# A change to a kernel

A Trainium2 kernel in raw Bass. Each change is traced through the code before it is run; then its result is given, and at the end why.

## The inputs

From the reference program:

~~~python
D_MODEL = 1024
BATCH = 1
SEQ = 1024
DEPTH = 1
DEC_BATCH = 8
DEC_SEQ = 4
PAST_LEN = 8192
PAGE_SIZE = 128
CONV_WIDTH = D_MODEL
CONV_K = 3
GDN_HEADS = 8
GDN_DK = 128
GDN_DV = 128
GDN_CONV_K = 4
GDN_CHUNK = 64
GDN_QK = GDN_HEADS * GDN_DK
GDN_V = GDN_HEADS * GDN_DV
GDN_CONV_CH = 2 * GDN_QK + GDN_V
MEM_TOKENS = 256
MEM_HEADS = 4
MEM_HEAD_DIM = D_MODEL // MEM_HEADS
MEM_Q = MEM_HEADS * MEM_HEAD_DIM
PEER_HEADS = 8
PEER_N_KEYS = 128
PEER_N_EXPERTS = PEER_N_KEYS * PEER_N_KEYS
PEER_D_KEY = 256
PEER_D_HALF = PEER_D_KEY // 2
PEER_TOPK = 16
PEER_BLOCK = 256
N_BRANCHES = 3
EPS = 1e-6
SPLITS = (CONV_WIDTH, CONV_WIDTH, CONV_WIDTH,
          GDN_QK, GDN_QK, GDN_V, GDN_V, GDN_HEADS, GDN_HEADS,
          MEM_Q, N_BRANCHES * D_MODEL)
IN_COLS = 3 * CONV_WIDTH + 2 * GDN_QK + 2 * GDN_V + 2 * GDN_HEADS + MEM_Q + N_BRANCHES * D_MODEL
kernel_name = 'hybrid_conv_gdn_mem_peer_step'
~~~

The reference program's inputs, by name, type and shape:

~~~text
x_prompt: float32 [1, 1024, 1024]
x_sample: float32 [8, 4, 1024]
mem_prompt: float32 [1, 256, 1024]
cache_mem_k: float32 [1, 8, 256, 4, 256]
cache_mem_v: float32 [1, 8, 256, 4, 256]
state_conv: float32 [1, 8, 2, 1024]
state_gdn_conv: float32 [1, 8, 3, 3072]
state_gdn: float32 [1, 8, 8, 128, 128]
norm_mix_g: float32 [1, 1024]
w_in: float32 [1, 1024, 11280]
conv_w: float32 [1, 3, 1024]
gdn_conv_w: float32 [1, 4, 3072]
gdn_a_log: float32 [1, 8]
gdn_dt_bias: float32 [1, 8]
gdn_norm_g: float32 [1, 128]
mem_norm_g: float32 [1, 1024]
w_mem_kv: float32 [1, 1024, 2048]
w_br_conv: float32 [1, 1024, 1024]
w_br_gdn: float32 [1, 1024, 1024]
w_br_mem: float32 [1, 1024, 1024]
w_out: float32 [1, 1024, 1024]
norm_ffn_g: float32 [1, 1024]
peer_w_q: float32 [1, 1024, 2048]
peer_sub_keys: float32 [1, 2, 8, 128, 128]
peer_u: float32 [1, 16384, 1024]
peer_v: float32 [1, 16384, 1024]
final_norm_g: float32 [1024]
~~~

## The kernel

This version passes the check below. Parts that the changes do not touch are left out, as marked.

~~~python
import math
from contextlib import ExitStack
import concourse.bass as bass
from concourse import mybir
P = 128
F32 = mybir.dt.float32
F32R = mybir.dt.float32r
I32 = mybir.dt.int32
U32 = mybir.dt.uint32
ALU = mybir.AluOpType
ACT = mybir.ActivationFunctionType
X = mybir.AxisListType.X
ds = bass.ds
D = 1024
KT = D // P
TP = 1024
NB, TS = 8, 4
NS = NB * TS
N = TP + NS
NCH = 3
CH = N // NCH
NT = 9
# ... lines 23 to 26 left out
MH = 4
# ... lines 28 to 34 left out
A_GAIN = A_TAP + CK
A_ROWS = A_GAIN + 4
MIX, FFN, FINAL, MEM = range(4)
# ... lines 38 to 41 left out
def chunk(c):
    return slice(c * CH, (c + 1) * CH)
class Weights:
    def __init__(self, nc, ctx, name, slots_of=None):
        def sem(n):
            return nc.alloc_semaphore(f"{name}_{n}")
        if slots_of:
            self.raw, self.high, self.low = slots_of.raw, slots_of.high, slots_of.low
        else:
            self.allocate(nc, ctx, name)
        self.landed = [sem("landed0"), sem("landed1")]
        self.high_made = sem("high_made")
        self.low_made = sem("low_made")
        self.product_done = sem("product_done")
        self.passed = sem("passed")
    def allocate(self, nc, ctx, name):
        self.raw = ctx.enter_context(nc.sbuf_tensor(name + "_raw", [P, 2, KT, P], F32))
        self.high = [ctx.enter_context(nc.sbuf_tensor(f"{name}_high{s}", [P, KT, P], F32R)) for s in range(2)]
        self.low = [ctx.enter_context(nc.sbuf_tensor(f"{name}_low{s}", [P, KT, P], F32R)) for s in range(2)]
def load_weights(sp, wt, dram, column, w, s, first=False):
# ... lines 62 to 66 left out
def cut_weights(pool, wt, s, turn, w, first=False):
# ... lines 68 to 75 left out
def multiply(pe, wt, high, low, banks, s, rows=P, cut=None):
    for n in range(NCH):
        for kk in range(KT):
# ... lines 79 to 86 left out
class Steps:
    def __init__(self, eng, sem, base=0):
        self.eng, self.sem, self.base, self.n = eng, sem, base, 0
# ... lines 90 to 102 left out
def start_up(nc, k, io, tmp, xT, high, low, wt, w_ab, w_ab_high, w_ab_low, kT, v_rows, mem_flat):
# ... lines 104 to 111 left out
    with ExitStack() as ctx:
        def sb(name, shape):
            return ctx.enter_context(nc.sbuf_tensor("su_" + name, shape, F32))
        def sem(name):
            return nc.alloc_semaphore("su_" + name)
# ... lines 117 to 121 left out
        sq = sb("sq", [P, 3, CH])
        root, rinv = sb("root", [P, CH]), sb("rinv", [P, CH])
# ... lines 124 to 132 left out
        squared, summed, rooted, inverted = sem("squared"), sem("summed"), sem("rooted"), sem("inverted")
        mem_normed, normed, high_made, low_made = sem("mem_normed"), sem("normed"), sem("high_made"), sem("low_made")
# ... lines 135 to 377 left out
        def _(dve):
# ... lines 379 to 392 left out
            def scale(n, c):
# ... lines 394 to 396 left out
                gain = k["chan_a"][:, c, A_GAIN + MIX:A_GAIN + MIX + 1]
# ... lines 398 to 415 left out
            for c in range(KT):
                gain = k["chan_a"][:, c, A_GAIN + MEM:A_GAIN + MEM + 1]
# ... lines 418 to 456 left out
def project_in(nc, k, io, tmp, high, low, wt, w_ab_high, w_ab_low):
# ... lines 458 to 463 left out
    with ExitStack() as ctx:
        def sb(name, shape, dt=F32):
            return ctx.enter_context(nc.sbuf_tensor(name, shape, dt))
        def sem(name):
            return nc.alloc_semaphore(name)
        ps = ctx.enter_context(nc.psum_tensor("p_in", [P, 2, 4, 512], F32))
# ... lines 470 to 603 left out
        def _(dve):
# ... lines 605 to 613 left out
            bias = k["dt_bias"][:, :].unsqueeze(1).broadcast_to([P, NT, H])
# ... lines 615 to 695 left out
SCALE = (D // MH) ** -0.5
# ... lines 697 to 700 left out
def attend(nc, k, io, tmp, kT, v_rows, q, qs, q_in, qs_in):
    tiles = TP // P
    R = MH * TS
    with ExitStack() as ctx:
        def sb(name, shape, dt=F32):
            return ctx.enter_context(nc.sbuf_tensor("at_" + name, shape, dt))
        def sem(name):
            return nc.alloc_semaphore("at_" + name)
        cache = sb("cache", [P, NB, MT, D])
        probs = sb("probs", [P, 2, MH, M])
        top, bias, total, inv = (sb(n, [P, 2, MH]) for n in ("top", "bias", "total", "inv"))
# ... lines 712 to 720 left out
        banks = ctx.enter_context(nc.psum_tensor("at_banks", [P, 8, 512], F32))
        cache_in = [sem(f"cache_in{b}") for b in range(NB)]
        stored = [sem("stored0"), sem("stored1")]
        scored, topped, biased, raised, inverted, normed, turned, kept, summed, out_kept = (
# ... lines 725 to 849 left out
        def _(act):
            def raise_scores(t):
# ... lines 852 to 855 left out
                for h in range(MH):
                    last = act.activation(probs[:, s, h, :], scores_of(t)[:, h, :], ACT.Exp, bias=bias[:, s, h:h + 1],
                                          scale=SCALE, accum_out=total[:, s, h:h + 1])
# ... lines 859 to 938 left out
HG = H // 2
# ... lines 940 to 944 left out
def gates_and_samples(nc, k, io, tmp, high, low, wt, w0, q, qs, q_in, qs_in):
# ... lines 946 to 951 left out
    with ExitStack() as ctx:
        def sb(name, shape, dt=F32):
            return ctx.enter_context(nc.sbuf_tensor("gs_" + name, shape, dt))
        def sem(name):
            return nc.alloc_semaphore("gs_" + name)
# ... lines 957 to 959 left out
        upto, after = sb("upto", [NS, NS]), sb("after", [NS, NS])
        level = sb("level", [NS, 2, NS])
        sq, root = sb("sq", [P, 2, H, NS]), sb("root", [P, 2, H, NS])
# ... lines 963 to 978 left out
        ps = ctx.enter_context(nc.psum_tensor("gs_ps", [P, 4, 512], F32))
# ... lines 980 to 983 left out
        squared, q_summed, rooted, inverted, normed = (sem(n) for n in ("squared", "q_summed", "rooted", "inverted", "normed"))
        cut, gates_made, summed, raised, weighed, beta_made = (
# ... lines 986 to 997 left out
        def wide(b, rows=slice(0, NS)):
# ... lines 999 to 1245 left out
            dve.tensor_tensor(after[:, :], k["after"][0:NS, 0:NS], k["same_seq"][:, :], ALU.mult).then_inc(cut, 1)
# ... lines 1247 to 1330 left out
def delta_prompt(nc, k, io, tmp, first, first_in, wt):
# ... lines 1332 to 1336 left out
    with ExitStack() as ctx:
        def sb(name, columns=P):
            return [ctx.enter_context(nc.sbuf_tensor(f"dp_{name}{g}", [P, HG, columns], F32)) for g in range(2)]
        def one(name, shape):
            return ctx.enter_context(nc.sbuf_tensor("dp_" + name, shape, F32))
        def sem(name):
            return nc.alloc_semaphore("dp_" + name)
# ... lines 1344 to 1356 left out
        v_in, k_out, read, v_new, o_state, o, o_sq = (
            sb(n) for n in ("v_in", "k_out", "read", "v_new", "o_state", "o", "o_sq"))
# ... lines 1359 to 1363 left out
        banks = ctx.enter_context(nc.psum_tensor("dp_ps", [P, 2, 4, HG, P], F32))
# ... lines 1365 to 1574 left out
        def _(act):
# ... lines 1576 to 1593 left out
            def make_norms(t, first=False):
# ... lines 1595 to 1599 left out
                act.activation(k_power[:, :], logs[:, 1, :], ACT.Exp, scale=-1.0).then_inc(m["norms_made"], 1)
            def invert_output(t, first=False):
# ... lines 1602 to 1604 left out
                act.activation(o_inv[:, :], o_log[:, :], ACT.Exp, scale=-0.5).then_inc(m["o_inverted"], 1)
# ... lines 1606 to 1699 left out
                pool.tensor_tensor(weight[g][:, :, :], over_heads(k["after"][:, :]), over_columns(of_group(beta_in, g)),
                                   ALU.mult).then_inc(m["beta_weighed"], 1)
# ... lines 1702 to 1914 left out
def multiply_by_rows(pe, wt, high, low, banks, s, cut=None, row_done=None):
    for kk in range(KT):
        if cut:
            pe.wait_ge(cut[0], cut[1] + kk + 1)
        for n in range(NCH):
            for a, b in ((wt.high[s], high), (wt.high[s], low), (wt.low[s], high)):
                last = pe.matmul(banks[:, n, 0:CH], a[:, kk, :], b[:, kk, chunk(n)],
                                 start=(kk == 0 and a is wt.high[s] and b is high),
                                 stop=(kk == KT - 1 and a is wt.low[s]))
        if kk == KT - 1:
# ... lines 1925 to 1931 stand in the diff
    with ExitStack() as ctx:
        def sb(name, shape, dt=F32):
# ... lines 1934 to 1940 stand in the diff
        w_raw = [wt.raw[:, 0, :, :], wt.raw[:, 1, :, :], sb("w_raw", [P, KT, P])[:, :, :]]
        w_high = wt.high + [sb("w_high", [P, KT, P], F32R)]
        w_low = wt.low + [sb("w_low", [P, KT, P], F32R)]
        merged = x2T
        root, rinv = gate[:, 0, chunk(0)], gate[:, 0, chunk(1)]
        sq = [gate[:, 1, chunk(n)] for n in range(NCH)]
        full = [part[:, j // NCH, chunk(j % NCH)] for j in range(2 * NCH)]
# ... lines 1948 to 1950 left out
        high_made, low_made, row_done, gated, merged_done, last_merged = (
            sem(n) for n in ("high_made", "low_made", "row_done", "gated", "merged_done", "last_merged"))
        weighed, w_raised = sem("weighed"), sem("w_raised")
        squared, summed, rooted, inverted, normed, h_high_made, h_low_made, x2_out = (
            sem(n) for n in ("squared", "summed", "rooted", "inverted", "normed", "h_high_made", "h_low_made", "x2_out"))
        block = ctx.enter_context(nc.Block())
        def unit(u):
            return u // KT, u % KT, W0 + u
        @block.sync
        def _(sp):
            def next_raw(st, c):
                sp.wait_ge(low_made, KT * st + c + 1)
                src = tmp[stages[st + 1][0]] if st < 2 else tmp["xT"]
                sp.dma_start(raw[:, ds(c, 1), :], src[:, ds(c, 1), :]).then_inc(raw_in, 16)
# ... lines 1965 to 1972 left out
            def store(n):
                sp.wait_ge(gated, W0 + KT * (n + 1))
                sp.dma_start(tmp["x2T"][:, :, chunk(n)], x2T[:, :, chunk(n)]).then_inc(x2_out, 16)
            for u in range(units):
# ... lines 1977 to 1979 left out
                else:
                    sp.wait_ge(wt.low_made, w - 2)
# ... lines 1982 to 1984 left out
            for u in range(2):
                sp.wait_ge(wt.low_made, W0 + units - 2 + u)
                load_weights(sp, wt_next, io["peer_w_q"], u * P, u, u, first=True)
            store(NCH - 1)
            sp.wait_ge(x2_out, 16 * NCH)
        @block.gpsimd
        def _(pool):
# ... lines 1992 to 1994 left out
            for u in range(2, units):
                _, _, w = unit(u)
                pool.wait_ge(w_raised, u - 1)
                pool.tensor_tensor(w_low[u % 3][:, :, :], w_raw[u % 3], w_high[u % 3][:, :, :].bitcast(F32),
                                   ALU.subtract).then_inc(wt.low_made, 1)
            for u in range(2):
                pool.wait_ge(wt.product_done, W0 + units - 2 + u)
                cut_weights(pool, wt_next, u, 0, u, first=True)
        @block.tensor
        def _(pe):
            def branch(st):
                for s in range(2):
                    w = st * KT + s
                    pe.wait_ge(wt.low_made, w + 1)
                    if st:
                        pe.wait_ge(gated, w - 1)
# ... lines 2011 to 2014 left out
                with pe.Fori(1, KT // 2 - 1) as i:
                    for s in range(2):
                        w = st * KT + 2 * i + s
                        pe.wait_ge(wt.low_made, w + 1)
                        pe.wait_ge(gated, w - 1)
                        multiply(pe, wt, high, low, ps[:, s, :, :], s)
                for s in range(2):
                    w = st * KT + KT - 2 + s
                    pe.wait_ge(wt.low_made, w + 1)
                    pe.wait_ge(gated, w - 1)
# ... lines 2025 to 2028 left out
            def rows(u, kks, cut=False):
                n, c, w = unit(u)
                for kk in kks:
                    if cut:
                        pe.wait_ge(low_made, W0 + kk + 1)
                    for a, b in ((w_high[u % 3], high), (w_high[u % 3], low), (w_low[u % 3], high)):
                        last = pe.matmul(ps[:, u % 2, n, 0:CH], a[:, kk, :], b[:, kk, chunk(n)],
                                         start=(kk == 0 and a is w_high[u % 3] and b is high),
                                         stop=(kk == KT - 1 and a is w_low[u % 3]))
                if KT - 1 in kks:
                    last.then_inc(wt.product_done, 1)
            def add_squares(u):
                n, c, w = unit(u)
# ... lines 2042 to 2048 stand in the diff
                pe.wait_ge(wt.low_made, W0 + u + 1)
                pe.wait_ge(gated, W0 + u - 1)
                rows(u, range(KT - 1), cut=True)
            for u in range(2):
                rows(u, [KT - 1], cut=True)
            for u in range(2, units):
                n, c, w = unit(u)
                pe.wait_ge(wt.low_made, w + 1)
                pe.wait_ge(gated, w - 1)
                if c == 0:
                    pe.wait_ge(low_made, W0 + KT + n)
                rows(u, range(KT))
# ... lines 2061 to 2066 stand in the diff
                for kk in range(KT):
                    if st == 0:
                        act.wait_ge(first_in[kk], 16)
                    else:
                        act.wait_ge(raw_in, 16 * KT * st)
# ... lines 2072 to 2075 left out
                    act.copy(high[:, kk, :], raw[:, kk, :]).then_inc(high_made, 1)
            def cut_merged():
# ... lines 2078 to 2081 left out
                act.wait_ge(wt.product_done, W0)
                for n in range(NCH):
                    act.wait_ge(last_merged, n + 1)
                    act.copy(high[:, KT - 1, chunk(n)], merged[:, KT - 1, chunk(n)]).then_inc(high_made, 1)
            def load_gates(st):
# ... lines 2087 to 2089 left out
                with act.Fori(1 if st == 0 else 0, KT // 2) as i:
                    for s in range(2):
                        w = st * KT + 2 * i + s
                        act.wait_ge(gated, w - 1)
# ... lines 2094 to 2099 left out
            def square(u):
                n, c, w = unit(u)
                act.wait_ge(gated, w + 1)
                if u >= 3:
                    act.wait_ge(summed, u - 2)
                act.activation(sq[u % 3], x2T[:, c, chunk(n)], ACT.Square).then_inc(squared, 1)
            def find_root(n):
# ... lines 2107 to 2113 stand in the diff
                    act.copy(high[:, c, chunk(n)], full[c % 6]).then_inc(h_high_made, 1)
            for st in range(3):
                cut(st)
                load_gates(st)
            cut_merged()
            raise_weights(2)
            for u in range(units):
                n, c, w = unit(u)
                if 1 <= u < units - 2:
# ... lines 2123 to 2128 left out
            find_root(NCH - 1)
            raise_h(NCH - 1, range(KT))
        @block.vector
        def _(dve):
            def cut(st, kks):
                for kk in kks:
                    dve.wait_ge(high_made, st * KT + kk + 1)
                    src = raw[:, kk, :] if st < 3 else merged[:, kk, :]
                    dve.tensor_tensor(low[:, kk, :], src, high[:, kk, :].bitcast(F32), ALU.subtract).then_inc(low_made, 1)
            def weigh(st, i, s):
# ... lines 2139 to 2145 left out
                last.then_inc(gated, 1)
                if st:
                    dve.wait_ge(gated, w + 1)
                    dve.tensor_tensor(merged[:, ds(c, 1), :], merged[:, ds(c, 1), :], part[:, s:s + 1, :], ALU.add).then_inc(merged_done, 1)
            def weigh_last():
                w = W0 - 1
                dve.wait_ge(wt.product_done, w + 1)
                dve.wait_ge(gate_in[1], 16 * (W0 // 2))
                for n in range(NCH):
                    dve.tensor_tensor(part[:, 1, chunk(n)], ps[:, 1, n, 0:CH], gate[:, 1, chunk(n)], ALU.mult).then_inc(weighed, 1)
                    dve.wait_ge(weighed, n + 1)
                    at = merged[:, KT - 1, chunk(n)]
                    dve.tensor_tensor(at, at, part[:, 1, chunk(n)], ALU.add).then_inc(last_merged, 1)
                dve.wait_ge(weighed, NCH)
                dve.sem_inc(gated, 1)
            def invert(n):
                dve.wait_ge(rooted, n + 1)
                if n:
                    dve.wait_ge(normed, KT * n)
                dve.reciprocal(rinv, root).then_inc(inverted, 1)
                dve.wait_ge(inverted, n + 1)
            def scale(n, cs):
                for c in cs:
                    j = KT * n + c
                    if j >= 6:
                        dve.wait_ge(h_low_made, KT * n + c - 5 if c >= 6 else KT * n)
                    dve.scalar_tensor_tensor(out=full[c % 6], in0=x2T[:, c, chunk(n)], scalar=gain[:, c, :], in1=rinv,
                                             op0=ALU.mult, op1=ALU.mult).then_inc(normed, 1)
            def cut_h(n, cs):
                for c in cs:
                    dve.wait_ge(h_high_made, KT * n + c + 1)
                    dve.tensor_tensor(low[:, c, chunk(n)], full[c % 6], high[:, c, chunk(n)].bitcast(F32), ALU.subtract).then_inc(h_low_made, 1)
# ... lines 2178 to 2189 left out
            for n in range(NCH):
                dve.wait_ge(high_made, W0 + KT + n)
                c = KT - 1
                dve.tensor_tensor(low[:, c, chunk(n)], merged[:, c, chunk(n)], high[:, c, chunk(n)].bitcast(F32), ALU.subtract).then_inc(low_made, 1)
            dve.wait_ge(raw_in, 16 * KT * 3)
            dve.wait_ge(low_made, W0 + KT + 2)
            for u in range(units):
                n, c, w = unit(u)
                dve.wait_ge(wt.product_done, w + 1)
                dve.tensor_tensor(x2T[:, c, chunk(n)], ps[:, u % 2, n, 0:CH], raw[:, c, chunk(n)], ALU.add).then_inc(gated, 1)
# ... lines 2200 to 2210 left out
            scale(n, range(6, KT))
# ... lines 2212 to 2216 left out
DC = 2
CD = ND // DC
# ... lines 2219 to 2229 left out
def part_of(n):
    return slice(n * CD, (n + 1) * CD)
def rounded(nc, ctx, name, shape):
    both = ctx.enter_context(nc.sbuf_tensor(name, shape, F32R))
# ... lines 2234 to 2240 stand in the diff
            return nc.alloc_semaphore("ea_" + name)
        self.u_raw = sb("u_raw", [P, 2, D])
# ... lines 2243 to 2249 stand in the diff
        self.stored = [sem("stored0"), sem("stored1")]
class Gathered:
    def __init__(self, nc, ctx, high_plain, low_plain):
        def sb(name, shape, dt=F32):
            return ctx.enter_context(nc.sbuf_tensor("gt_" + name, shape, dt))
        def columns(of, t):
            return of[:, :, t * P:(t + 1) * P]
        self.index = sb("index", [P, G, P], U32)
        self.gate = sb("gate", [P, G, P])
        self.h_row = [columns(high_plain, t) for t in range(G)]
        self.sum_row = [columns(low_plain, t) for t in range(G)]
        self.x2T = low_plain[:, :, 0:GT]
        self.act = high_plain[:, 0:G, SUMMED * P:(SUMMED + 1) * P]
def gather(pool, table, index, t, slot, row, landed):
    pool.indirect_dma_start(row, None, table, bass.IndirectOffsetOnAxis(ap=index[:, t, slot:slot + 1], axis=0)).then_inc(landed, 16)
def load_u(eng, acts, io, e, s, cut=None):
    if cut is not None:
# ... lines 2267 to 2270 left out
    load_u(eng, acts, io, e, s, cut=e - 1)
def act_chunk(pe, acts, high, low, e, s, n, first=False):
    if n == 0:
        pe.wait_ge(acts.uT_low_made, e + 1)
    if not first:
        pe.wait_ge(acts.chunk_kept, DC * e + n - 1)
    for c in range(KT):
        for a, b in ((acts.uT_high[s], high), (acts.uT_high[s], low), (acts.uT_low[s], high)):
            last = pe.matmul(acts.banks[:, n, 0:CD], a[:, c, :], b[:, c, dense(n)],
                             start=(c == 0 and a is acts.uT_high[s] and b is high),
                             stop=(c == KT - 1 and a is acts.uT_low[s]))
    last.then_inc(acts.chunk_done, 1)
def raise_u(act, acts, e, nth, s, first=False):
    act.wait_ge(acts.u_in[s], 16 * nth + 16)
    if not first:
        act.wait_ge(acts.chunk_done, DC * (e - 1))
    act.copy(acts.uT_high[s][:, :, :], acts.u_raw[:, s, :].rearrange("p (k c) -> p k c", c=P)).then_inc(acts.uT_high_made, 1)
def gelu_chunk(act, acts, tmp, e, nth, s, n, first=False):
    if n == 0 and not first:
        act.wait_ge(acts.stored[s], 16 * nth)
    act.wait_ge(acts.chunk_done, DC * e + n + 1)
    act.activation(acts.coef[:, s, part_of(n)], acts.banks[:, n, 0:CD], ACT.Gelu).then_inc(acts.chunk_kept, 1)
    if n == DC - 1:
        act.wait_ge(acts.chunk_kept, DC * e + n + 1)
        act.dma_start(tmp["acts"][ds(e, 1), :, :].rearrange("o p n -> p (o n)"), acts.coef[:, s, :]).then_inc(acts.stored[s], 16)
def cut_u(dve, acts, e, s):
# ... lines 2297 to 2303 stand in the diff
    with ExitStack() as ctx:
        def sb(name, shape, dt=F32):
# ... lines 2306 to 2313 stand in the diff
        score = [free[:, s * NT * P:(s + 1) * NT * P].rearrange("q (t c) -> q t c", t=NT) for s in range(2)]
        rest = free[:, 2 * NT * P:3 * NT * P].rearrange("q (t c) -> q t c", t=NT)
        rows = free[:, 3 * NT * P:6 * NT * P].rearrange("q (t n c) -> q t n c", t=NT, n=3)
        keys = free[:, 3 * NT * P:3 * NT * P + tiles * P].rearrange("q (h s c) -> q h s c", s=2, c=P)
        cand = free[:, 6 * NT * P:6 * NT * P + NT * PAIRS].rearrange("q (t c) -> q t c", t=NT)
# ... lines 2319 to 2330 left out
        is_rank = [picks[:, p * TK * TOPK:(p + 1) * TK * TOPK].rearrange("q (t a) -> q t a", a=TOPK) for p in range(2)]
        chosen = picks[:, 0:3 * (NT - G) * P].rearrange("q (n t) -> q n t", n=3)
# ... lines 2333 to 2336 left out
        prod_done, prod_kept, h_turned, h_kept = sem("prod_done"), sem("prod_kept"), sem("h_turned"), sem("h_kept")
# ... lines 2338 to 2340 left out
        def _(sp):
# ... lines 2342 to 2347 left out
            with sp.Fori(1, tiles // 2) as i:
                for u in range(2):
                    w = 2 * i + u
                    sp.wait_ge(wt.low_made, w - 1)
                    pass_waits(sp, acts.u_passed)
                    sp.dma_start(wt.raw[:, u, :, :], io["peer_w_q"][:, ds(w * P, P)].rearrange("(k p) c -> p k c", p=P)).then_inc(wt.landed[u], 16)
# ... lines 2354 to 2371 left out
                pool.tensor_tensor(row(h, p), v[:, :, :, 0], v[:, :, :, 1], ALU.add).then_inc(picked, 1)
        def pick_last(pool):
            pool.wait_ge(ranked, 2 * (H - 1) + 1)
            v = is_rank[0].rearrange("p (t k) a -> p t k a", t=NT)
            pool.tensor_tensor(v, v, where[0][:, :, :].unsqueeze(2).broadcast_to([P, NT, TOPK, TOPK]), ALU.mult).then_inc(picked0, 1)
# ... lines 2377 to 2383 stand in the diff
            pool.tensor_tensor(wt.low[u][:, :, :], wt.raw[:, u, :, :], wt.high[u][:, :, :].bitcast(F32),
                               ALU.subtract).then_inc(wt.low_made, 1)
        @block.gpsimd
        def _(pool):
# ... lines 2388 to 2397 left out
        def score_bank(t):
            return ps[:, t // 4, (t % 4) * P:(t % 4 + 1) * P]
        @block.tensor
        def _(pe):
# ... lines 2402 to 2408 stand in the diff
                        for a, b in ((wt.high[u], high), (wt.high[u], low), (wt.low[u], high)):
                            last = pe.matmul(prod[:, n, 0:CH], a[:, kk, :], b[:, kk, chunk(n)],
                                             start=(kk == 0 and a is wt.high[u] and b is high),
                                             stop=(kk == KT - 1 and a is wt.low[u]))
                    last.then_inc(prod_done, 1)
            def scores(i, u, first=False):
                w = 2 * i + u
                pe.wait_ge(prod_kept, NCH * (w + 1))
# ... lines 2417 to 2422 left out
            def act_tiles(i, u, first=False):
                for s in range(2):
                    for n in range(DC):
# ... lines 2426 to 2456 left out
            for e in range(HEAD_TILES * H, ROUTE_TILES):
                for n in range(DC):
# ... lines 2459 to 2470 left out
        def _(act):
            def keep_scores(w, s, first=False):
                act.wait_ge(scored, w + 1)
                if not first:
                    act.wait_ge(found, w - 1)
# ... lines 2476 to 2484 stand in the diff
                act.activation(shifted[:, :, :], shifted[:, :, :], ACT.Exp).then_inc(raised, 1)
            def raise_second(i, u, first=False):
                e = HEAD_TILES * i + 2 * u + 1
                raise_u(act, acts, e, HEAD_TILES // 2 * i + u, 1, first=first)
            def act_tiles(i, u, first=False):
                half = HEAD_TILES // 2 * i + u
                for s in range(2):
                    e = HEAD_TILES * i + 2 * u + s
                    if s:
                        raise_u(act, acts, e + 1, half + 1, 0)
                    for n in range(DC):
# ... lines 2496 to 2502 stand in the diff
            keep_scores(0, 0, first=True)
            act_tiles(0, 1)
            raise_second(1, 0)
            keep_q(1, 0)
# ... lines 2507 to 2509 left out
            keep_q(1, 1)
# ... lines 2511 to 2513 left out
            with act.Fori(2, H) as i:
                raise_second(i, 0)
                keep_q(i, 0)
# ... lines 2517 to 2519 left out
                keep_q(i, 1)
# ... lines 2521 to 2531 left out
            for t in range(G):
                act.wait_ge(h_turned, t + 1)
                act.copy(gt.h_row[t], prod[:, 0:2, :].rearrange("p b (c n) -> p (b c) n", n=P)).then_inc(h_kept, 1)
# ... lines 2535 to 2684 left out
def spread_gates(nc, k, io, tmp, high, low, room, picks, wt, acts, gt):
    UN = 4
    BT = GATE_BLOCK
    blocks = ND // BT
    units = 2 * BT // UN
# ... lines 2690 to 2695 left out
    PARTS, STORE_AT = 4, (0, 3, 5, 7)
    assert PARTS == TILES
    with ExitStack() as ctx:
        def sb(name, shape, dt=F32):
            return ctx.enter_context(nc.sbuf_tensor("sg_" + name, shape, dt))
        def sem(name):
            return nc.alloc_semaphore("sg_" + name)
# ... lines 2703 to 2709 left out
        ps = ctx.enter_context(nc.psum_tensor("sg_ps", [P, SLOTS, UN, P], F32))
# ... lines 2711 to 2723 left out
        def _(pool):
# ... lines 2725 to 2728 left out
            for i in range(rounds):
                for r in range(units):
                    at = (i * units + r) * UN
                    first_key = keys[r % SLOTS][:, 0, :, :]
                    pool.wait_ge(hot_made, i * units + r + 1)
# ... lines 2734 to 2739 left out
        def _(dve):
# ... lines 2741 to 2746 left out
            def round_of(i, first=False):
                if not first:
                    dve.wait_ge(hot_made, units * i)
                dve.tensor_copy(now[:, :, :], chosen[:, 0:2, ds(i * 2 * BT, 2 * BT)]).then_inc(now_made, 1)
                dve.wait_ge(now_made, i + 1)
                for r in range(units):
                    s = r % SLOTS
                    if not (first and r < SLOTS):
                        dve.wait_ge(spread, units * i + r - (SLOTS - 1))
# ... lines 2756 to 2769 left out
            dve.tensor_copy(gt.act[:, SUMMED, :], dots[:, :]).then_inc(dots_kept, 1)
        @block.tensor
        def _(pe):
            def unit(i, r, first=False):
                s = r % SLOTS
                pe.wait_ge(hot_weighed, units * i + r + 1)
                if not (first and r < SLOTS):
                    pe.wait_ge(kept, units * i + r - (SLOTS - 1))
# ... lines 2778 to 2791 left out
        def _(act):
            def keep(i, r):
                act.wait_ge(spread, units * i + r + 1)
# ... lines 2795 to 2807 left out
            act.copy(h_row[:, :].rearrange("p (c n) -> p c n", n=P), gt.h_row[SUMMED]).then_inc(h_here, 1)
# ... lines 2809 to 2814 left out
        def _(sp):
            sp.dma_start(gt.x2T, tmp["x2T"][:, :, 0:GT]).then_inc(x2_in, 16)
            def store_part(i, bs, q, at):
                sp.wait_ge(kept, at)
                part = slice(q * P // PARTS, (q + 1) * P // PARTS)
                sp.dma_start(tmp["gates"][ds(2 * i + bs, 1), :, part, :].rearrange("o j i n -> j (o i) n"), out[bs][:, part, :]).then_inc(stored[bs], 16)
# ... lines 2821 to 2838 left out
def experts(nc, k, io, tmp, high, low, yT, acts, wt, gt, gates_stored):
# ... lines 2840 to 2848 left out
    with ExitStack() as ctx:
        def sb(name, shape, dt=F32):
            return ctx.enter_context(nc.sbuf_tensor("ex_" + name, shape, dt))
        def sem(name):
            return nc.alloc_semaphore("ex_" + name)
# ... lines 2854 to 2865 left out
        x2_in, x2_turned, sums_here, kept_in, multiplied, summed = (
# ... lines 2867 to 2883 left out
        units = DC * KT
# ... lines 2885 to 2976 left out
        def _(pe):
# ... lines 2978 to 3016 left out
            def last_values():
                pe.wait_ge(lv_low_made, 2 * turns)
                pe.wait_ge(acts.chunk_kept, first_chunk(LAST, 1) + DC)
                pe.wait_ge(l_low_made, 2 * turns)
                for q in range(units):
                    n, c = q // KT, q % KT
                    pe.wait_ge(summed, KT * turns + q - 1)
# ... lines 3024 to 3044 left out
        def _(act):
# ... lines 3046 to 3059 left out
            def gelu(g, s, first=False):
                for n in range(DC):
# ... lines 3062 to 3066 left out
                    act.activation(acts.coef[:, s, part_of(n)], acts.banks[:, n, 0:CD], ACT.Gelu).then_inc(acts.chunk_kept, 1)
# ... lines 3068 to 3070 left out
            def raise_dots(g):
                act.wait_ge(row_used, ROWS * g + U_ROWS)
                act.activation(gt.act[:, 0:LOOPED, ds(EACH * g, EACH)], dots[:, :, :], ACT.Gelu).then_inc(dots_raised, 1)
            def turn(g, first=False, last=False):
# ... lines 3075 to 3081 left out
                if first:
                    for t in range(G):
                        act.wait_ge(x2_turned, t + 1)
                        act.copy(gt.sum_row[t], out_banks[t]).then_inc(sums_here, 1)
# ... lines 3086 to 3097 left out
            def finish(size, squares, of, t):
                act.activation(squares, of, ACT.Square, accum_out=out_total[0:size, t:t + 1]).then_inc(out_squared, 1)
                act.wait_ge(out_squared, t + 1)
                act.activation(out_root[0:size, t:t + 1], out_total[0:size, t:t + 1], ACT.Sqrt, bias=k["eps"][0:size, 0:1],
                               scale=1.0 / D).then_inc(out_rooted, 1)
# ... lines 3103 to 3105 left out
            act.activation(gt.act[:, SUMMED, :], gt.act[:, SUMMED, :], ACT.Gelu).then_inc(dots_raised, 1)
# ... lines 3107 to 3123 left out
        def _(dve):
# ... lines 3125 to 3129 left out
            def weigh_live(g, s):
                dve.wait_ge(gate_in, 16 * (2 * g + 1) + 16)
                dve.wait_ge(acts.chunk_kept, first_chunk(g, s) + DC)
# ... lines 3133 to 3150 left out
            def sum_up(g, c):
                dve.wait_ge(multiplied, KT * g + c + 1)
                at = sumT[:, c, :].rearrange("p (n m) -> p n m", n=DC)
                dve.tensor_tensor(at, at, ps_y[:, c % 3, :, 0:CD], ALU.add).then_inc(summed, 1)
# ... lines 3155 to 3168 left out
            def make_coefs(g):
# ... lines 3170 to 3172 left out
                dve.tensor_tensor(coefs[:, :, :], gt.act[:, :, at], gt.gate[:, :, at], ALU.mult).then_inc(coefs_made, 1)
# ... lines 3174 to 3257 left out
            def sum_last(n, c):
# ... lines 3259 to 3261 left out
                dve.tensor_tensor(at, at, last_bank(q), ALU.add).then_inc(summed, 1)
# ... lines 3263 to 3290 left out
def build(nc, io):
    tmp = {name: nc.dram_tensor("tmp_" + name, shape, F32, kind="Internal").ap()
           for name, shape in dict(
               xT=(P, KT, N), ya=(P, KT, N), qkv=(P, 3 * KT, N), z=(P, KT, N), mq=(P, KT, N), gate=(P, 3 * KT, N),
               ym=(P, KT, N), yb=(P, KT, N), x2T=(P, KT, N), gates=(ND // GATE_BLOCK, P, P, GATE_BLOCK),
               acts=(STASHED, P, ND)).items()}
    with ExitStack() as ctx:
        def sb(name, shape, dt=F32):
            return ctx.enter_context(nc.sbuf_tensor(name, shape, dt))
        k = dict(ones=sb("ones", [P, P]), eps=sb("eps", [P, 1]), ident=sb("ident", [P, P]),
                 iota_i=sb("iota_i", [P, P], I32), iota=sb("iota", [P, P]), upto=sb("upto", [P, P]),
                 after=sb("after", [P, P]), same_seq=sb("same_seq", [NS, NS]), chan_a=sb("chan_a", [P, KT, 32]),
                 gdn_gain=sb("gdn_gain", [P, 1]), dt_bias=sb("dt_bias", [P, H]),
                 a_log=sb("a_log", [P, H]), glog=sb("glog", [P, NT, H]), beta=sb("beta", [P, NT, H]))
        def gain(n):
            return k["chan_a"][:, :, A_GAIN + n:A_GAIN + n + 1]
        with nc.cleanup_on_exit(), ExitStack() as memory:
# ... lines 3308 to 3313 left out
            with nc.cleanup_on_exit(), ExitStack() as part:
                k["chan_g"] = part.enter_context(nc.sbuf_tensor("chan_g", [P, 3 * KT, 32], F32))
                w_ab_high, w_ab_low = (part.enter_context(nc.sbuf_tensor(n, [P, KT, 2 * H], F32R)) for n in ("w_ab_high", "w_ab_low"))
                high = part.enter_context(nc.sbuf_tensor("h_high", [P, KT, N], F32R))
                low = part.enter_context(nc.sbuf_tensor("h_low", [P, KT, N], F32R))
                wt = Weights(nc, part, "w_in")
                with nc.sbuf_tensor("xT", [P, KT, N], F32) as xT, nc.sbuf_tensor("w_ab", [P, KT, 2 * H], F32) as w_ab:
# ... lines 3321 to 3326 left out
        with nc.cleanup_on_exit(), nc.sbuf_tensor("yT", [P, KT, N], F32) as yT:
            with ExitStack() as streams:
                wt_merge = Weights(nc, streams, "w_mb")
                wt_keys = Weights(nc, streams, "w_tk", slots_of=wt_merge)
                first_in = [nc.alloc_semaphore(f"ya_in{kk}") for kk in range(KT)]
                with nc.cleanup_on_exit(), ExitStack() as part:
                    for name, shape in (("decays", [P, 3, NT, H]), ("beta_decay", [P, NT, H])):
                        k[name] = part.enter_context(nc.sbuf_tensor(name, shape, F32))
                    delta_prompt(nc, k, io, tmp, yT, first_in, wt_merge)
# ... lines 3336 to 3346 stand in the diff
    import numpy as _np
    import concourse.bacc as _bacc
    from concourse.bass_utils import run_bass_kernel_spmd as _run
    nc = _bacc.Bacc("TRN2", target_bir_lowering=False, num_devices=1)
    tokens = [_np.reshape(inputs[name], (-1, D)) for name in ("x_prompt", "x_sample")]
    u_tiles = _np.reshape(inputs["peer_u"], (NE // P, P, KT, P)).transpose(0, 3, 2, 1)
    named = dict(inputs, x=_np.concatenate(tokens), mem=inputs["mem_prompt"], peer_uT=u_tiles)
    io, arrays = {}, {}
    for name, shape in SHAPES.items():
        arrays["in_" + name] = _np.ascontiguousarray(_np.reshape(named[name], shape))
        io[name] = nc.dram_tensor("in_" + name, shape, F32, kind="ExternalInput").ap()
    for name, shape in OUTS.items():
        io[name] = nc.dram_tensor(name, shape, F32, kind="ExternalOutput").ap()
    build(nc, io)
    r = _run(nc, [arrays], core_ids=[0]).results[0]
    return (r["out_y"][:TP].reshape(1, TP, D), r["out_y"][TP:].reshape(NB, TS, D),
            r["out_mem_k"].reshape(1, 1, M, MH, D // MH), r["out_mem_v"].reshape(1, 1, M, MH, D // MH),
            r["out_conv_p"].reshape(1, 1, CK - 1, D), r["out_gconv_p"].reshape(1, 1, GK - 1, 3 * D),
            r["out_gdn_p"].reshape(1, 1, H, P, P), r["out_conv_s"].reshape(1, NB, CK - 1, D),
            r["out_gconv_s"].reshape(1, NB, GK - 1, 3 * D), r["out_gdn_s"].reshape(1, NB, H, P, P))
~~~

## The check

Each version is built for the chip and then run in the instruction-level simulator with its race detector on. The run must end, and the outputs must be finite and agree with the reference within bounds. A version can fail by a data race, a semaphore race, a deadlock, NaN or inf, wrong values, a read of memory that it has not written, or a refusal by the build. The simulator fills memory that was never written with NaN and refuses most reads of bytes that still belong to an earlier tile. The race detector takes semaphore waits and drains, with what follows from them, as order. Queue order serves between TensorE's matmuls and transposes, except in the row-tile case below; on another engine it does not order a compute instruction's write after an earlier compute instruction's read, whatever the distance. It also counts as data races, when nothing orders them, two engines on one PSUM bank and 32-partition quadrant, reads included; two matmuls from different row tiles of one tiling mode into one bank and quadrant; and two Pool instructions in which different Q7 cores both read or both write the same 16 partitions, the cores being counted from each operand's start partition. A wait on an engine's compute instruction covers its earlier compute instructions. Most reads of SBUF or PSUM bytes last written under another tensor's name are refused, padding included.

## Change 1, to the kernel above

~~~diff
--- before.py
+++ after.py
@@ -1925,7 +1925,8 @@
             last.then_inc(wt.product_done, 1)
         elif row_done:
             last.then_inc(row_done, 1)
-def merge_branches(nc, k, io, tmp, raw, first_in, high, low, wt, wt_next, gain):
+NEXT_MADE = 2
+def merge_branches(nc, k, io, tmp, raw, first_in, high, low, wt, wt_next, gain, wide, square_banks):
     stages = BRANCHES
     W0 = 3 * KT
     units = NCH * KT
@@ -1934,7 +1935,7 @@
             return ctx.enter_context(nc.sbuf_tensor("mb_" + name, shape, dt))
         def sem(name):
             return nc.alloc_semaphore("mb_" + name)
-        ps = ctx.enter_context(nc.psum_tensor("mb_ps", [P, 2, 4, 512], F32))
+        ps = wide
         x2T = sb("x2T", [P, KT, N])
         gate = sb("gate", [P, 2, N])
         part = sb("part", [P, 2, N])
@@ -2042,7 +2043,7 @@
                 pe.wait_ge(squared, u + 1)
                 if c == 0 and n >= 2:
                     pe.wait_ge(rooted, n - 1)
-                pe.matmul(ps[:, n % 2, 3, 0:CH], k["ones"][:, :], sq[u % 3], start=(c == 0), stop=(c == KT - 1)).then_inc(summed, 1)
+                pe.matmul(square_banks[:, n % 2, 0:CH], k["ones"][:, :], sq[u % 3], start=(c == 0), stop=(c == KT - 1)).then_inc(summed, 1)
             for st in range(3):
                 branch(st)
             for u in range(2):
@@ -2061,6 +2062,15 @@
                 add_squares(u - 2)
             for u in range(units - 2, units):
                 add_squares(u)
+            pe.wait_ge(wt_next.low_made, 1)
+            pe.wait_ge(gated, W0 + units - 1)
+            for n in range(NEXT_MADE):
+                pe.wait_ge(h_low_made, KT * (n + 1))
+                for kk in range(KT):
+                    for a, b in ((wt_next.high[0], high), (wt_next.high[0], low), (wt_next.low[0], high)):
+                        pe.matmul(ps[:, 0, n, 0:CH], a[:, kk, :], b[:, kk, chunk(n)],
+                                  start=(kk == 0 and a is wt_next.high[0] and b is high),
+                                  stop=(kk == KT - 1 and a is wt_next.low[0]))
         @block.scalar
         def _(act):
             def cut(st):
@@ -2107,7 +2117,7 @@
                 act.wait_ge(summed, KT * (n + 1))
                 if n:
                     act.wait_ge(inverted, n)
-                act.activation(root, ps[:, n % 2, 3, 0:CH], ACT.Sqrt, bias=k["eps"][:, 0:1], scale=1.0 / D).then_inc(rooted, 1)
+                act.activation(root, square_banks[:, n % 2, 0:CH], ACT.Sqrt, bias=k["eps"][:, 0:1], scale=1.0 / D).then_inc(rooted, 1)
             def raise_h(n, cs):
                 for c in cs:
                     act.wait_ge(normed, KT * n + c + 1)
@@ -2234,7 +2244,7 @@
     size = 4 * math.prod(shape[1:])
     return both, nc.alloc_sbuf_tensor_at(name + "_plain", shape, F32, offset=nc.sbuf_base - size)
 class Acts:
-    def __init__(self, nc, ctx):
+    def __init__(self, nc, ctx, banks):
         def sb(name, shape, dt=F32):
             return ctx.enter_context(nc.sbuf_tensor("ea_" + name, shape, dt))
         def sem(name):
@@ -2243,7 +2253,7 @@
         self.uT_high = [sb(f"uT_high{s}", [P, KT, P], F32R) for s in range(2)]
         self.uT_low, self.u_plain = zip(*[rounded(nc, ctx, f"ea_uT_low{s}", [P, KT, P]) for s in range(2)])
         self.coef = sb("coef", [P, 2, ND])
-        self.banks = ctx.enter_context(nc.psum_tensor("ea_banks", [P, DC, 512], F32))
+        self.banks = banks
         self.u_in, self.u_passed = [sem("u_in0"), sem("u_in1")], sem("u_passed")
         self.uT_high_made, self.uT_low_made = sem("uT_high_made"), sem("uT_low_made")
         self.chunk_done, self.chunk_kept = sem("chunk_done"), sem("chunk_kept")
@@ -2297,7 +2307,7 @@
     dve.wait_ge(acts.uT_high_made, e + 1)
     dve.tensor_tensor(acts.uT_low[s][:, :, :], acts.u_raw[:, s, :].rearrange("p (k c) -> p k c", c=P),
                       acts.uT_high[s][:, :, :].bitcast(F32), ALU.subtract).then_inc(acts.uT_low_made, 1)
-def top_experts(nc, k, io, tmp, high, low, room, picks, wt, acts, gt):
+def top_experts(nc, k, io, tmp, high, low, room, picks, wt, acts, gt, wide):
     HK = H * TOPK
     TK = NT * TOPK
     tiles = 2 * KT
@@ -2306,8 +2316,7 @@
             return ctx.enter_context(nc.sbuf_tensor("tk_" + name, shape, dt))
         def sem(name):
             return nc.alloc_semaphore("tk_" + name)
-        ps = ctx.enter_context(nc.psum_tensor("tk_ps", [P, 3, 512], F32))
-        prod = ctx.enter_context(nc.psum_tensor("tk_prod", [P, NCH, 512], F32))
+        prod, ps = wide[:, 0, :, :], wide[:, 1, :, :]
         keysT = sb("keysT", [P, tiles, P])
         qT = [sb(f"qT{s}", [P, NT * P]) for s in range(2)]
         free = room[:, :, :].rearrange("q c n -> q (c n)")
@@ -2377,7 +2386,7 @@
         def cut_queries(pool, i, u):
             w = 2 * i + u
             pool.wait_ge(wt.landed[u], 16 * i + 16)
-            pool.wait_ge(prod_done, NCH * (w - 1))
+            pool.wait_ge(prod_done, NCH * (w - 1) - NEXT_MADE)
             pass_waits(pool, wt.passed)
             pool.tensor_copy(wt.high[u][:, :, :], wt.raw[:, u, :, :]).then_inc(wt.high_made, 1)
             pool.wait_ge(wt.high_made, w + 1)
@@ -2402,7 +2411,7 @@
             def product(i, u, first=False):
                 w = 2 * i + u
                 pe.wait_ge(wt.low_made, w + 1)
-                for n in range(NCH):
+                for n in range(NEXT_MADE if first else 0, NCH):
                     if not first:
                         pe.wait_ge(prod_kept, NCH * (w - 1) + n + 1)
                     for kk in range(KT):
@@ -2476,9 +2485,10 @@
                 for b in range(2):
                     act.copy(score[s][:, 4 * b:4 * b + 4, :], ps[:, b, :].rearrange("p (t k) -> p t k", k=P))
                 act.copy(score[s][:, NT - 1, :], score_bank(NT - 1)).then_inc(score_kept, 1)
-            def keep_q(i, u):
+            def keep_q(i, u, first=False):
                 for n in range(NCH):
-                    act.wait_ge(prod_done, NCH * (2 * i + u) + n + 1)
+                    if not (first and n < NEXT_MADE):
+                        act.wait_ge(prod_done, NCH * (2 * i + u) + n + 1 - NEXT_MADE)
                     act.copy(qT[u][:, chunk(n)], prod[:, n, 0:CH]).then_inc(prod_kept, 1)
             def raise_sums(h):
                 act.wait_ge(shifted_done, h + 1)
@@ -2496,7 +2506,7 @@
                         gelu_chunk(act, acts, tmp, e, half, s, n, first=first)
             raise_u(act, acts, 0, 0, 0, first=True)
             raise_second(0, 0, first=True)
-            keep_q(0, 0)
+            keep_q(0, 0, first=True)
             act_tiles(0, 0, first=True)
             raise_second(0, 1)
             keep_q(0, 1)
@@ -3336,11 +3346,15 @@
                 with nc.cleanup_on_exit(), ExitStack() as part:
                     high, high_plain = rounded(nc, part, "h2_high", [P, KT, N])
                     low, low_plain = rounded(nc, part, "h2_low", [P, KT, N])
-                    merge_branches(nc, k, io, tmp, yT, first_in, high, low, wt_merge, wt_keys, gain(FFN))
-                    acts = Acts(nc, part)
+                    banks = part.enter_context(nc.psum_tensor("ea_banks", [P, DC, 512], F32))
+                    shared = ExitStack()
+                    wide = shared.enter_context(nc.psum_tensor("wide", [P, 2, NCH, 512], F32))
+                    merge_branches(nc, k, io, tmp, yT, first_in, high, low, wt_merge, wt_keys, gain(FFN), wide, banks)
+                    acts = Acts(nc, part, banks)
                     gt = Gathered(nc, part, high_plain, low_plain)
                     with nc.sbuf_tensor("picks", [P, 2 * NT * TOPK * TOPK], F32) as picks:
-                        top_experts(nc, k, io, tmp, high, low, yT, picks, wt_keys, acts, gt)
+                        top_experts(nc, k, io, tmp, high, low, yT, picks, wt_keys, acts, gt, wide)
+                        shared.close()
                         gates_stored = spread_gates(nc, k, io, tmp, high, low, yT, picks, wt_merge, acts, gt)
                     experts(nc, k, io, tmp, high, low, yT, acts, wt_merge, gt, gates_stored)
 def kernel(**inputs):
~~~

### Trace

1. The hunks, in the diff's order.
 - `NEXT_MADE = 2` is added, and `merge_branches` gains `wide` and `square_banks`.
 - `ps = wide` replaces the [P, 2, 4, 512] tensor `mb_ps`.
 - `add_squares` writes `square_banks[:, n % 2]` where it wrote `ps[:, n % 2, 3]`.
 - PE gains two waits, then for n = 0, 1 a wait and 24 matmuls into `ps[:, 0, n, 0:CH]`, with no increment.
 - `find_root` reads `square_banks`.
 - `Acts` takes `banks` from outside.
 - `top_experts` takes `wide`: `prod` is `wide[:, 0]`, `ps` is `wide[:, 1]`.
 - `cut_queries` waits for `prod_done` lowered by 2.
 - `product` starts at n = 2 when `first`.
 - `keep_q` skips two waits when `first` and lowers the others by 2; its first call passes `first=True`.
 - `build` allocates `ea_banks`, then `wide`, and closes `wide` before `spread_gates`.

2. PSUM space. `ea_banks` is [P, 2, 512] fp32, 2 banks. `wide` is [P, 2, 3, 512], 6 banks. The sum is 8, which is all the Trainium skill's PSUM page gives. The old `mb_ps` was 8 banks, so the merge stage held no other PSUM. The old stage had 2 + 3 + 3 = 8 as well, so `top_experts` holds nothing more. Each matmul output of `CH` columns is 352 * 4 = 1408 bytes and starts on a bank. `spread_gates` needs room for `sg_ps`; `shared.close()` returns 6 banks before it. `wide` is the last PSUM tensor opened at that point, because the ones opened later (`picks`, the tensors of `Acts` and `gt`) lie in SBUF. The close is last-in-first-out within PSUM.

3. Shape of `ps` in the merge stage. `multiply` gets `ps[:, s, :, :]` and uses n in 0..2. `rows` uses `ps[:, u % 2, n, 0:CH]` with n at most 2, and so do `weigh_last` and the residual add. Index 3 was used only by the squares, which moved. The body of `weigh` (2139 to 2145) is left out.

4. Square banks. For n = 0, 1, 2 the banks are 0, 1, 0. PE at n = 2, c = 0 waits `rooted` >= 1, which is `find_root(0)` having read bank 0. ACT waits `summed` 8, 16, 24. The order is unchanged and the operand legal. No other engine touches these banks in this block.

5. Are the weights ready for the new matmuls? They read `wt_next.high[0]` and `wt_next.low[0]`, the same tensors as `wt.high[0]`, `wt.low[0]` through `slots_of`. Pool runs `cut_weights(pool, wt_next, u, 0, u, first=True)` after `wt.product_done` >= W0 + 22 = 46 for u = 0. Unit 21 is the 46th product, and 21 % 3 = 0 is the last use of slot 0; unit 22 uses slot 1 and unit 23 the third. The first `low_made` increment of `wt_next` comes with the slot 0 cut, as `top_experts`' w + 1 = 1 wait also takes it. `pe.wait_ge(wt_next.low_made, 1)` closes this. The cut of slot 1 touches other bytes.

6. Are the banks free? `ps[:, 0, 0]` last held unit 6, `ps[:, 0, 1]` unit 14. Unit 22 is in `ps[:, 0, 2]`, unit 23 in `ps[:, 1, 2]`. `gated` stands at 24 after `weigh_last` and at 24 + 23 = 47 once unit 22 is read. PE waits W0 + units - 1 = 47. The only DVE read of PSUM that can remain is unit 23, in another bank. No collision of PE and DVE.

7. Are the moving operands ready? `high[:, c, chunk(n)]` is written by `raise_h`, then DVE waits `h_high_made` and writes `low` with `h_low_made`. For n = 0 the wait is 8, for n = 1 it is 16. `cut_h` needs `h_high_made` 8n + c + 1, so the increments run in chunk order. While PE reads chunks 0 and 1, ACT and DVE may write chunk 2, which is columns 704 to 1055 and disjoint. `F32R` against `F32R` is what every product here uses. `start` is true only for kk = 0 with high and high, `stop` for kk = 7 with low weights.

8. Can these waits hang? Behind `h_low_made` stand `normed`, `inverted`, `rooted`, `summed`. PE has issued all of `add_squares` first, through unit 23. Chunk 1 needs `summed` 16, chunk 2 needs 24; neither needs a new matmul. Pool's cut needs product 46, already issued. SP loads after `wt.low_made`, also earlier. No cycle.

9. The handover. The new matmuls have no increment, and `keep_q(0, 0, first=True)` copies `prod[:, 0]` and `prod[:, 1]` on ACT with no wait. What orders ACT's read after PE's write? Only the end of the merge stage's `nc.Block()`. Other cross-engine orders already rest on that boundary: `h_low_made` belongs to `merge_branches`, yet the next block's PE reads `low` chunk 2, last written by DVE, and its printed wait is Pool's `wt.low_made`. Pool's cut in turn depended on `product_done`, not on `h_low_made`. So a DVE to PE order comes from the boundary. Whether the boundary drains PE as well is not in the printed lines. The Trainium skill's PSUM page says that an increment on a sequencer-only instruction signals no completion while a drain does; a boundary that makes DVE's final write visible must wait for completion, and one that treats engines alike covers PE. This is the residual risk.

10. Names at the handover. The matmuls write under `wide` and ACT reads under `wide`, so no read crosses a name. The bits of banks 0 and 1 are not cleared meanwhile: `first_mm` of the n = 2 product clears only its own bank.

11. Counts of `prod_done`. Tile 0 now gives 1 increment, each later tile 3, so tile w ends at 3(w + 1) - 2.
 - `keep_q` at w = 0, n = 2: 0 + 3 - 2 = 1. At w = 1, n = 0: 3 + 1 - 2 = 2. At w = 15, n = 2: 45 + 3 - 2 = 46, the total 1 + 45. All reachable and exact.
 - `cut_queries` at w = 2: 3 - 2 = 1, tile 0 finished, which also follows the merge matmuls on the PE queue; at w = 15: 42 - 2 = 40 = 3 * 14 - 2, tile 13 finished, same slot.
 - `prod_kept` still rises 3 per tile. `product(0, 1)` waits 1, 2, 3 and `scores` 3(w + 1), unchanged. The call of `product` for tile 0 is in left-out lines. Its `first` must mean w = 0 alone, since w = 1 needs the `prod_kept` waits.
 - Other waits on `prod_done`, if any, are not printed.

12. Views. `prod[:, 0:2, :].rearrange("p b (c n) -> p (b c) n")` now acts on a slice of `wide`; bank step 512 and c step 128 with 4 entries still merge to 8 steps of 128. `score_bank(8)` is `ps[:, 2, 0:128]`, inside 3 banks. `acts.banks` is first written in `top_experts` after the boundary behind `find_root(2)`.

13. Weighing. The riskiest new access is ACT's unwaited read of `prod[:, 0]` and `prod[:, 1]`, closed by the block boundary that already orders `low` chunk 2 for PE. If that failed for PE, a data race would come first. The other waits and counts match in every traced trip, so the forecast is a pass.

Verdict before the run: it passes the check (chance of passing: 87 in 100).

### Result

The version passed the check.

## Why change 1 passed

A near version read memory that it had not written, or went out of bounds:

~~~text
RuntimeError: Attempt to read data for psum tensor tk_prod (id: 12) accessed memory that's potentially conflicting with
  - mb_ps (line 1938, 
~~~

From that version to this one (the hunks that bear on the fault; 5 others are left out):

~~~diff
--- before.py
+++ after.py
@@ -1936,5 +1936,5 @@
         def sem(name):
             return nc.alloc_semaphore("mb_" + name)
-        ps = ctx.enter_context(nc.psum_tensor("mb_ps", [P, 2, 4, 512], F32))
+        ps = wide
         x2T = sb("x2T", [P, KT, N])
         gate = sb("gate", [P, 2, N])
@@ -2254,5 +2254,5 @@
         self.uT_low, self.u_plain = zip(*[rounded(nc, ctx, f"ea_uT_low{s}", [P, KT, P]) for s in range(2)])
         self.coef = sb("coef", [P, 2, ND])
-        self.banks = ctx.enter_context(nc.psum_tensor("ea_banks", [P, DC, 512], F32))
+        self.banks = banks
         self.u_in, self.u_passed = [sem("u_in0"), sem("u_in1")], sem("u_passed")
         self.uT_high_made, self.uT_low_made = sem("uT_high_made"), sem("uT_low_made")
@@ -2317,6 +2317,5 @@
         def sem(name):
             return nc.alloc_semaphore("tk_" + name)
-        prod = ctx.enter_context(nc.psum_tensor("tk_prod", [P, NCH, 512], F32))
-        ps = ctx.enter_context(nc.psum_tensor("tk_ps", [P, 3, 512], F32))
+        prod, ps = wide[:, 0, :, :], wide[:, 1, :, :]
         keysT = sb("keysT", [P, tiles, P])
         qT = [sb(f"qT{s}", [P, NT * P]) for s in range(2)]
@@ -3348,9 +3347,13 @@
                     high, high_plain = rounded(nc, part, "h2_high", [P, KT, N])
                     low, low_plain = rounded(nc, part, "h2_low", [P, KT, N])
-                    merge_branches(nc, k, io, tmp, yT, first_in, high, low, wt_merge, wt_keys, gain(FFN))
-                    acts = Acts(nc, part)
+                    banks = part.enter_context(nc.psum_tensor("ea_banks", [P, DC, 512], F32))
+                    shared = ExitStack()
+                    wide = shared.enter_context(nc.psum_tensor("wide", [P, 2, NCH, 512], F32))
+                    merge_branches(nc, k, io, tmp, yT, first_in, high, low, wt_merge, wt_keys, gain(FFN), wide, banks)
+                    acts = Acts(nc, part, banks)
                     gt = Gathered(nc, part, high_plain, low_plain)
                     with nc.sbuf_tensor("picks", [P, 2 * NT * TOPK * TOPK], F32) as picks:
-                        top_experts(nc, k, io, tmp, high, low, yT, picks, wt_keys, acts, gt)
+                        top_experts(nc, k, io, tmp, high, low, yT, picks, wt_keys, acts, gt, wide)
+                        shared.close()
                         gates_stored = spread_gates(nc, k, io, tmp, high, low, yT, picks, wt_merge, acts, gt)
                     experts(nc, k, io, tmp, high, low, yT, acts, wt_merge, gt, gates_stored)
~~~

The easiest place to break is the handover of tile 0's first two chunks. PE writes them in the merge stage with `pe.matmul(ps[:, 0, n, 0:CH], ...)`, and ACT reads them in the next stage with `act.copy(qT[u][:, chunk(n)], prod[:, n, 0:CH])`. Two lines make these the same bytes under one name: `ps = wide` and `prod, ps = wide[:, 0, :, :], wide[:, 1, :, :]`. `wide` stays open until `shared.close()`.

The near version wrote under `mb_ps` and read under a newly allocated `tk_prod`. Its message, as far as it is printed, names these two tensors. The deciding rule is the check's own: most reads of SBUF or PSUM bytes last written under another tensor's name are refused.

Whether the addresses differed too is not shown. `Acts` opened the two-bank `ea_banks` before `tk_prod`, but neither the placement nor the banks that the near version's matmuls wrote are printed. With one `wide` kept open across both stages, the question does not arise.

ACT has no wait for the two chunks. The end of the merge block must order its read, and the pass agrees with that in the simulator. The counts fit as well: tile 0 raises `prod_done` once, and `keep_q` and `cut_queries` subtract `NEXT_MADE`.

The trace in hindsight. The forecast was right. Step 10 decided it: writes and read both go by `wide`, the very difference from the near version. Step 9 found the other risk, the unwaited ACT read. It inferred from `low` chunk 2 that the block boundary orders engines, and left open whether PE is covered; the simulator run settles that for the check, not for the chip. Step 11 rested on the left-out call of `product`. The recounted values hold: 46 for the last `keep_q`, 40 for the last `cut_queries`, 47 for `gated`, product 46 for Pool's cut. Step 3 left the body of `weigh` open, and the pass raises nothing against it.

To carry over. When a change computes a PSUM result in one stage and reads it in the next, check that both stages use one tensor kept open across the boundary, that something orders the first read, and that every count on the shortened semaphore drops by the moved increments.
